# A change to a kernel

A Trainium2 kernel in Tile. Each change is traced through the code before it is run; then its result is given, and at the end why.

## The inputs

From the reference program:

~~~python
D_MODEL = 1024
BATCH = 1
SEQ = 1024
DEPTH = 1
DEC_BATCH = 8
DEC_SEQ = 8
PAST_LEN = 2048
PAGE_SIZE = 128
N_HEADS = 8
Q_LORA = 384
KV_LORA = 256
NOPE_DIM = 128
ROPE_DIM = 64
V_DIM = D_MODEL // N_HEADS
D_CONV = D_MODEL
CONV_W = 3
D_FF = 4 * D_MODEL
Q_BLOCK = 128
ROPE_THETA = 10000.0
EPS = 1e-6
ATTN_SCALE = (NOPE_DIM + ROPE_DIM) ** -0.5
IN_SPLITS = (Q_LORA, Q_LORA + KV_LORA, Q_LORA + KV_LORA + ROPE_DIM,
             Q_LORA + KV_LORA + ROPE_DIM + D_CONV,
             Q_LORA + KV_LORA + ROPE_DIM + 2 * D_CONV,
             Q_LORA + KV_LORA + ROPE_DIM + 3 * D_CONV)
D_IN = Q_LORA + KV_LORA + ROPE_DIM + 3 * D_CONV + 2 * D_MODEL
kernel_name = "hybrid_mla_shortconv_adaln_decoder_step"
_drawn_inputs = setup_inputs
def setup_inputs(seed: int = 0) -> dict:
    key = jax.random.key(seed)
    ks = jax.random.split(key, 24)
    n_pages = PAST_LEN // PAGE_SIZE
    n_used = DEC_BATCH * n_pages
    n_pool = (n_used * 5) // 4
    f32 = jnp.float32
    nrm = lambda k, s, sc: jax.random.normal(k, s, f32) * sc
    page_table = jax.random.permutation(ks[0], n_pool)[:n_used].reshape(DEC_BATCH, n_pages).astype(jnp.int32)
    return {
        "x_prompt": nrm(ks[1], (BATCH, SEQ, D_MODEL), 1.0),
        "x_sample": nrm(ks[2], (DEC_BATCH, DEC_SEQ, D_MODEL), 1.0),
        "cache_ckv": nrm(ks[3], (DEPTH, n_pool, PAGE_SIZE, KV_LORA), 1.0),
        "cache_krope": nrm(ks[4], (DEPTH, n_pool, PAGE_SIZE, ROPE_DIM), 1.0),
        "state_conv": nrm(ks[5], (DEPTH, DEC_BATCH, CONV_W - 1, D_CONV), 0.5),
        "page_table": page_table,
        "c_prompt": nrm(ks[6], (BATCH, D_MODEL), 1.0),
        "c_sample": nrm(ks[7], (DEC_BATCH, D_MODEL), 1.0),
        "w_ada": nrm(ks[8], (DEPTH, D_MODEL, 6 * D_MODEL), 0.5 * D_MODEL ** -0.5),
        "b_ada": nrm(ks[9], (DEPTH, 6 * D_MODEL), 0.02),
        "g_attn": 1.0 + nrm(ks[10], (DEPTH, D_MODEL), 0.02),
        "w_in": nrm(ks[11], (DEPTH, D_MODEL, D_IN), D_MODEL ** -0.5),
        "g_q": 1.0 + nrm(ks[12], (DEPTH, Q_LORA), 0.02),
        "w_q_b": nrm(ks[13], (DEPTH, Q_LORA, N_HEADS * (NOPE_DIM + ROPE_DIM)), Q_LORA ** -0.5),
        "g_kv": 1.0 + nrm(ks[14], (DEPTH, KV_LORA), 0.02),
        "w_kv_b": nrm(ks[15], (DEPTH, KV_LORA, N_HEADS * (NOPE_DIM + V_DIM)), KV_LORA ** -0.5),
        "conv_w": nrm(ks[16], (DEPTH, CONV_W, D_CONV), CONV_W ** -0.5),
        "w_o": nrm(ks[17], (DEPTH, D_MODEL, D_MODEL), D_MODEL ** -0.5),
        "g_mlp": 1.0 + nrm(ks[18], (DEPTH, D_MODEL), 0.02),
        "w_1": nrm(ks[19], (DEPTH, D_MODEL, D_FF), D_MODEL ** -0.5),
        "w_2": nrm(ks[20], (DEPTH, D_FF, D_MODEL), D_FF ** -0.5),
        "g_final": 1.0 + nrm(ks[21], (D_MODEL,), 0.02),
    }
def setup_inputs(seed=0):
    import zlib
    import numpy as np
    out = dict(_drawn_inputs(seed))
    spreads = {}
    factors = {'cache_ckv': 8.0,
     'cache_krope': 8.0,
     'g_q': 8.0,
     'w_q_b': 3.474,
     'g_kv': 2.911,
     'g_mlp': 6.673,
     'g_final': 7.713,
     'state_conv': 2.679}
    for name, (base, spread) in spreads.items():
        noise = np.random.default_rng([zlib.crc32(name.encode()), seed]).standard_normal(out[name].shape)
        drawn = base * np.exp(spread * noise) if base else spread * noise
        out[name] = __import__('jax').numpy.asarray(drawn.astype(out[name].dtype))
    for name, factor in factors.items():
        out[name] = (out[name] * factor).astype(out[name].dtype)
    return out
~~~

## The kernel

This version passes the check below. Parts that the changes do not touch are left out, as marked.

~~~python
from contextlib import ExitStack
import concourse.bass as bass
import concourse.tile as tile
from concourse import mybir
from concourse._compat import with_exitstack
from concourse.masks import make_identity
F32 = mybir.dt.float32
F32R = mybir.dt.float32r
I32 = mybir.dt.int32
AF = mybir.ActivationFunctionType
ALU = mybir.AluOpType
AX = mybir.AxisListType
PSUM = bass.MemoryType.PSUM
DRAM = bass.MemoryType.DRAM
P = 128
D = 1024
KT = D // P
TP = 1024
NSEQ = 8
NTOK = 8
# ... lines 21 to 29 stand in the diff
FF = 4096
NPG = 16
PAST = 2048
NEWK = PAST + NS
EPS = 1e-6
SCALE = (128 + 64) ** -0.5
PG = 2
BK, BV = 3, 3
NB = 13
RQ, RD = 2.5, 3.8
C_GA, C_GM, C_GF, C_GQ, C_GKV, C_CW, C_BADA = 0, 8, 16, 24, 27, 29, 53
NCV = 101
@with_exitstack
def hybrid_step(ctx, tc, xT, cT, wada, cvec, win, wqbs, wqn, wqr, wuk, wuv, wukT, wo, w1, w2,
# ... lines 44 to 46 left out
    def pool(**k):
        if k.get("space") != DRAM:
            k["reuse_waits"] = "tile"
        return tc.tile_pool(**k)
    def scope():
        return ctx.enter_context(ExitStack())
    const = ctx.enter_context(pool(name="const", bufs=1))
    dram = ctx.enter_context(pool(name="dram", bufs=1, space=DRAM))
    def bc(ap, n):
        return ap.unsqueeze(len(ap.shape)).broadcast_to(list(ap.shape) + [n])
    def f(ap):
        return ap.bitcast(F32)
    def split(h, l, src, eng=None):
        nc.scalar.copy(h, src)
        (eng or nc.vector).tensor_tensor(l, src, f(h), ALU.subtract)
    def seqs(ap):
        return ap.rearrange("p (b t) -> p b t", t=NTOK)
    cv = const.tile([P, NCV], F32, name="cv")
    pcc = scope()
# ... lines 66 to 72 left out
    nc.vector.memset(f(ones), 1.0)
    epsq = const.tile([P, 1], F32, name="epsq")
    nc.vector.memset(epsq, EPS)
    mod = const.tile([P, 24, 2, 10], F32, name="mod")
    cl = cc.tile([P, KT, 64], F32R, name="cl")
    A1 = cc.tile([P, KT, 10], F32, name="A1")
    A2 = const.tile([P, KT, 10], F32, name="A2")
    ga_d = dram.tile([NH, P, T], F32, name="ga_d")
    gbc_d = dram.tile([NH, P, T], F32, name="gbc_d")
    qa_d = dram.tile([P, 3, TP], F32, name="qa_d")
# ... lines 83 to 89 stand in the diff
        h = wp.tile([P, 1024], F32R, name="wh", tag="wh")
        l = wp.tile([P, 1024], F32R, name="wl", tag="wl")
        split(h[:, :n], l[:, :n], raw[:, :n], eng)
        return h, l
    def ones_sum(ps, ssum, wk, n):
        sh = wk.tile([P, 364], F32R, name="ssh", tag="ssh")
        sl = wk.tile([P, 364], F32R, name="ssl", tag="ssl")
        split(sh[:, :n], sl[:, :n], ssum)
        nc.tensor.matmul(ps[:, :n], ones, sh[:, :n], start=True, stop=False)
        nc.tensor.matmul(ps[:, :n], ones, sl[:, :n], start=False, stop=True)
    def rsqrt(r, ps, wk, n, C):
        y = wk.tile([P, 364], F32, name="rsy", tag="rsy")
        t = wk.tile([P, 364], F32, name="rst", tag="rst")
        nc.scalar.activation(y[:, :n], ps[:, :n], AF.Ln, bias=epsq, scale=1.0 / C)
        nc.scalar.activation(y[:, :n], y[:, :n], AF.Exp, scale=-0.5)
        nc.scalar.activation(t[:, :n], y[:, :n], AF.Square)
        nc.vector.scalar_tensor_tensor(t[:, :n], ps[:, :n], C * EPS, t[:, :n], ALU.add, ALU.mult)
        nc.vector.tensor_scalar(t[:, :n], t[:, :n], -0.5 / C, 1.5, ALU.mult, ALU.add)
        nc.vector.tensor_tensor(r, y[:, :n], t[:, :n], ALU.mult)
    def ada_load(wp, blk, eng=None):
        hs = []
        for q in range(2):
            h, l = load_w(wp, wada[blk, :, q * 1024:(q + 1) * 1024], 1024, eng if q else None)
            hs.append((h.rearrange("p (k n) -> p k n", k=4), l.rearrange("p (k n) -> p k n", k=4)))
        return hs
    def ada_mm(wk, mm, hs):
        ps = mm()
# ... lines 117 to 123 left out
        lo = wk.tile([10, 256], F32, name="adl", tag="adl", bufs=1)
        md = wk.tile([10, 256], F32, name="adm", tag="adm", bufs=1)
        nc.scalar.copy(lo, ps[32:42, :256])
        nc.vector.tensor_tensor(md, ps[0:10, :256], lo, ALU.add)
        return md
    def ada_fin(mm, blk, md):
# ... lines 130 to 132 left out
        b = cv[:, C_BADA + 2 * blk:C_BADA + 2 * blk + 2]
        nc.vector.tensor_tensor(mod[:, blk], pt[:, :20].rearrange("p (s c) -> p s c", s=2), bc(b, 10), ALU.add)
    def mod_split(uh, ul, x, r, A, B, c0, n, t, wk, pl=False):
        e = min(c0 + n, TP) - c0
        w = t[:, :e]
        nc.vector.scalar_tensor_tensor(w, x[:, :e], A[:, 0:1], r[:, :e], ALU.mult, ALU.mult)
        if pl:
            nc.scalar.activation(w, w, AF.Identity, bias=B[:, 0:1])
            split(uh[:, :e], ul[:, :e], w, nc.gpsimd)
        else:
            nc.scalar.activation(uh[:, :e], w, AF.Identity, bias=B[:, 0:1])
            nc.vector.scalar_tensor_tensor(ul[:, :e], w, B[:, 0:1], f(uh[:, :e]), ALU.add, ALU.subtract)
        if c0 + n > TP:
            s = wk.tile([P, NS], F32, name="mss", tag="mss")
            tt = nc.gpsimd.tensor_tensor
            tt(s, x[:, e:n], r[:, e:n], ALU.mult)
            tt(seqs(s), seqs(s), bc(A[:, 1:9], NTOK), ALU.mult)
            tt(seqs(s), seqs(s), bc(B[:, 1:9], NTOK), ALU.add)
            nc.scalar.copy(uh[:, e:n], s)
            tt(ul[:, e:n], s, f(uh[:, e:n]), ALU.subtract)
    uh, ul = [], []
    def ch_of(t, c0, n):
        return t[c0] if isinstance(t, dict) else t[:, c0:c0 + n]
    def mmk(ps, n, w, c0, k):
        a, b = w[0][:, k * P:(k + 1) * P], w[1][:, k * P:(k + 1) * P]
        h, l = ch_of(uh[k], c0, n), ch_of(ul[k], c0, n)
# ... lines 159 to 161 left out
    def mm24(ps, n, w, c0):
        for k in range(KT):
            mmk(ps, n, w, c0, k)
    pb = scope()
    upool = pb.enter_context(pool(name="upool", bufs=1))
    for k in range(KT):
        uh.append(upool.tile([P, T], F32R, name=f"uh{k}"))
        ul.append(upool.tile([P, T], F32R, name=f"ul{k}"))
    psm = pb.enter_context(pool(name="psm", bufs=4, space=PSUM))
    psx = pb.enter_context(pool(name="psx", bufs=1, space=PSUM, side="right"))
    wp = pb.enter_context(pool(name="wp", bufs=3))
    wk = pb.enter_context(pool(name="wk", bufs=2))
    gw = pb.enter_context(pool(name="gw", bufs=1))
    pdc = scope()
    dc = pdc.enter_context(pool(name="dc", bufs=1, side="right"))
# ... lines 177 to 184 left out
    convs = wk.tile([P, NH, 9, 2], F32, name="convs", bufs=1)
# ... lines 186 to 196 left out
    ssum = gw.tile([P, T], F32, name="ssum", tag="bz")
# ... lines 198 to 208 left out
    def half(i):
        if i < 14:
            hl = hls[i % 3]
        else:
            hl = hls[0] if i == 14 else [gw.tile([P, 1024], F32R, name="w15", tag=t) for t in ("vb", "bz")]
# ... lines 214 to 217 left out
    def rms_cols(dst, pt, wk, parts, n, C):
        st = list(range(0, n - P, P)) + [n - P]
# ... lines 220 to 226 left out
        nc.scalar.activation(r, r, AF.Exp, scale=-0.5)
# ... lines 228 to 237 left out
    nc.scalar.activation(sg, cin, AF.Exp, scale=-1.0)
# ... lines 239 to 246 left out
    sq = gw.tile([P, T], F32, name="sq", tag="vb")
# ... lines 248 to 262 left out
        ps = aux(("S", "tp")[k % 2])
# ... lines 264 to 274 left out
        for w, acc in zip(wq, accs):
# ... lines 276 to 286 left out
        for c0, n in CH:
# ... lines 288 to 294 left out
    def low_tile(kind, j, w, acc=None):
# ... lines 296 to 299 left out
        for ci, (c0, n) in enumerate(CH):
# ... lines 301 to 306 left out
            else:
                sq = wka.tile([P, 364], F32, name="lsq", tag="lsq")
# ... lines 309 to 324 left out
    for c0, n in CH:
        ps = mm()
# ... lines 327 to 354 left out
    st = wk.tile([P, NH, NSEQ, 2], F32, name="st", bufs=1)
# ... lines 356 to 369 left out
    def queries():
# ... lines 371 to 385 left out
        cs = rs[:, 0].unsqueeze(1).broadcast_to([64, NH, 32])
# ... lines 387 to 389 left out
        tt = nc.gpsimd.tensor_tensor
# ... lines 391 to 399 left out
        def put(dst, ps):
            src = ps.rearrange("p (h j s t) -> p s j h t", h=NH, s=2, t=NTOK)
# ... lines 402 to 414 left out
        pl = [aux("o"), aux("o2")]
# ... lines 416 to 440 left out
    def load_k(j, s, g):
        raw = ds.tile([P, PG, 384], F32, name="kraw", tag="kraw", bufs=BK)
# ... lines 443 to 450 left out
    def load_v(j, s, g):
        raw = ds.tile([P, PG, CL], F32, name="nraw", tag="nraw", bufs=BV)
# ... lines 453 to 470 left out
    def decode():
# ... lines 472 to 480 left out
        def p_t(Pp, g):
# ... lines 482 to 485 left out
            PT = ds.tile([P, PG, 4, 64], F32R, name="PT", tag="PT", bufs=2)
            src = pt[:, :PG * P].rearrange("p (g s n) -> p g s n", g=PG, s=2)
# ... lines 488 to 492 left out
        for j in range(4):
# ... lines 494 to 520 left out
            src = pt[:64, :P].rearrange("p (s n) -> p s n", s=2)
# ... lines 522 to 529 left out
            for g in range(NG_):
                PT = PTn
# ... lines 532 to 551 left out
            for c in range(2):
                src = pt[:, c * P:(c + 1) * P].rearrange("p (s h t) -> p h s t", s=2, h=NH)
# ... lines 554 to 573 left out
    NV = TP + 2 + NSEQ * (NTOK + 2)
    NZ = NV - 2
    def tail(c0, n):
        return min(c0 + n, TP) - c0
    def gate_tile(hd, i, w, sh):
        if i == 0:
            sh["vb"] = gw.tile([P, NV], F32, name="vb", tag="vb")
            sh["z"] = gw.tile([P, NV], F32, name="z", tag="z")
            sh["cg"] = gw.tile([P, T], F32, name="cg", tag="cg")
# ... lines 583 to 587 left out
        if i == 2:
            sh["bz"] = gw.tile([P, T], F32, name="bz", tag="bz")
        bz = sh.get("bz")
        for c0, n in CH:
# ... lines 592 to 617 left out
    def dense(first):
# ... lines 619 to 624 left out
        nxt, pend, sh = first, None, {}
        for p, (hd, i) in enumerate(items):
# ... lines 627 to 633 left out
            else:
                if i == 0:
                    sh = {}
# ... lines 637 to 644 left out
        for _ in side:
# ... lines 646 to 661 left out
    def load_s(src, n, tag, bufs):
        raw = wpc.tile([P, 512], F32, name="raw", tag="raw", bufs=2)[:, :n]
# ... lines 664 to 673 left out
    def load_t(pl, src, j):
        h = pl.tile([P, TP], F32R, name=f"lh{j}")
        l = pl.tile([P, TP], F32R, name=f"ll{j}")
        for a in (slice(0, 512), slice(512, 1024)):
            raw = wpc.tile([P, 512], F32, name="raw", tag="raw", bufs=2)
# ... lines 679 to 696 left out
    for _ in dn:
# ... lines 698 to 721 left out
    HB = 512
# ... lines 723 to 730 left out
    def u_rope(hp, c0):
# ... lines 732 to 734 left out
        ps = mmc() if hp else psS.tile([P, 2, 512], F32, name="S", tag="S")[:, 0]
# ... lines 736 to 738 left out
        cs = slice(c0, c0 + HB)
        nc.scalar.copy(stk[0][:64, cs], q[:64])
        nc.vector.tensor_tensor(stk[0][64:, cs], q[:64], f(stk[0][:64, cs]), ALU.subtract)
        nc.scalar.copy(stk[1][64:, cs], q[64:])
        nc.vector.tensor_tensor(stk[1][:64, cs], q[64:], f(stk[1][64:, cs]), ALU.subtract)
    def u_v(hp, kb2):
        vh, vl = vs[hp, kb2] = [wc.tile([P, 2, 256], F32R, name=x_, tag=x_, bufs=6) for x_ in ("vh", "vl")]
        wvh, wvl = w_p[hp][1]
        ps = mmc()
        for u in range(2):
            ks = slice((2 * kb2 + u) * P, (2 * kb2 + u + 1) * P)
            i = 0
            for c in range(2):
                w = slice(c * 256, c * 256 + 256)
# ... lines 753 to 756 left out
        split(vh.rearrange("p a n -> p (a n)"), vl.rearrange("p a n -> p (a n)"), ps)
    def tpc():
        return psm2.tile([P, 4, P], F32, name="tp", tag="tp")
    def u_qk(hd, which, c0):
        if (which, c0) == (0, 0):
            qk[hd] = [wc.tile([P, TP], F32R, name=x_, tag=x_) for x_ in ("qh", "ql", "kh", "kl")]
        h, l = qk[hd][2 * which:2 * which + 2]
        ps = mmc() if hd or which == 0 else tpc().rearrange("p a n -> p (a n)")
        if which == 0:
# ... lines 766 to 768 left out
        cs = slice(c0, c0 + HB)
        split(h[:, cs], l[:, cs], ps)
# ... lines 771 to 774 left out
    def s_tile(hd, i):
# ... lines 776 to 780 left out
        q_ = slice(i * P, (i + 1) * P)
        S = psS.tile([P, 2, 512], F32, name="S", tag="S")
        for e in reversed(range(ne)):
            cs = slice(e * w, (e + 1) * w)
            o = S[:, e, :w]
            nc.tensor.matmul(o, qh[:, q_], kh[:, cs], start=True, stop=False)
            nc.tensor.matmul(o, qh[:, q_], kl[:, cs], start=False, stop=False)
            nc.tensor.matmul(o, ql[:, q_], kh[:, cs], start=False, stop=False)
            nc.tensor.matmul(o, stk[:, q_], khh[:, cs], start=False, stop=False)
            nc.tensor.matmul(o, stk[:, q_], kll[:, cs], start=False, stop=True)
        dg = S[:, ne - 1, w - P:w]
        nc.vector.tensor_tensor(dg, dg, tri, ALU.add)
# ... lines 793 to 796 left out
        Pt = wc.tile([P, TP], F32, name="Pt", tag="Pt", bufs=3)
        sm = wc.tile([P, 1], F32, name="sm", tag="sm", bufs=3)
        nc.scalar.activation(Pt[:, :n].rearrange("p (e w) -> p e w", e=ne), sv, AF.Exp,
                             bias=mx, scale=SCALE, accum_out=sm)
        rc = wc.tile([P, 1], F32, name="rc", tag="rc", bufs=3)
        nc.vector.reciprocal(rc, sm)
        nc.scalar.mul(Pt[:, :n], Pt[:, :n], rc)
        return Pt
    def t_tile(i, Pt, PT):
        u = i % 2
        for b0 in range(0, i + 1, 4):
            nb = min(4, i + 1 - b0)
            if b0 // 4 >= len(PT):
                PT.append([wc.tile([P, 4, 256], F32R, name=x_, tag=x_, bufs=3) for x_ in ("PTh", "PTl")])
# ... lines 811 to 814 left out
            dst = slice(u * P, (u + 1) * P)
            split(h[:, :nb, dst], l[:, :nb, dst], tp[:, :nb])
    def av(hd, m, PT):
        cs = slice(m * 256, (m + 1) * 256)
        ga = wc.tile([P, 256], F32, name="ga", tag="ga")
        gb = wc.tile([P, 256], F32, name="gb", tag="gb", bufs=1)
        nc.sync.dma_start(ga, ga_d[hd, :, cs])
        nc.sync.dma_start(gb, gbc_d[hd, :, cs])
        v_ = slice((hd % 2) * P, (hd % 2) * P + P)
        o = mmc()
        nk = 2 * m + 2
        for b in range(nk):
            c0 = 0 if b < nk - 1 else P
            h, l = (t[:, b % 4, c0:] for t in PT[b // 4])
            vh, vl = (t[:, b % 2, v_] for t in vs[hd // 2, b // 2])
            nc.tensor.matmul(o[:, c0:256], vh, h, start=(b == 0), stop=False)
            nc.tensor.matmul(o[:, c0:256], vl, h, start=False, stop=False)
            nc.tensor.matmul(o[:, c0:256], vh, l, start=False, stop=(b == nk - 1))
# ... lines 833 to 840 stand in the diff
    first = units_pair(0)
# ... lines 842 to 860 stand in the diff
        w_p[hp] = w_pair(hp)
    fill = []
    Ps = {t: s_tile(0, t) for t in range(2)}
    PT, pend = [], None
    NT_ = NH * 8
    for t in range(NT_):
        hd, i = divmod(t, 8)
        if i == 0:
            if hd + 1 < NH:
                if hd:
# ... lines 871 to 874 left out
                if hd % 2 == 0 and hd + 2 < NH:
                    up_ = units_pair(hd // 2 + 1)
                    fill += up_[:2]
                    fill[1] = lambda u=fill[1], p=hd // 2 + 1: w_next(p, u)
                elif hd % 2 == 1:
                    fill += up_[2:4]
            else:
                papc.close()
                pwr.close()
                xlp = ctx.enter_context(pool(name="xlp", bufs=1, side="right"))
                pw = scope()
# ... lines 886 to 896 stand in the diff
                        if k < KT - 1:
# ... lines 898 to 904 stand in the diff
                        mds.append(ada_load(wpd, b + 1))
                    else:
                        wos.extend(load_w(wpd, wo[o]) for o in range(2))
                    md = ada_mm(wkd, mmc, cur)
                    fins.append(lambda: ada_fin(mmc, b, md))
                    if len(fins) > 1:
                        fins.pop(0)()
                def f_wo(o):
                    if fins:
                        fins.pop(0)()
                    wos.append(load_w(wpd, wo[(o + 2) % KT]))
                    ps = mmc()
                    mm24(ps, n0, wos[o], 0)
                    residual(o, ps, 0, 0, n0)
# ... lines 919 to 930 left out
        if i % 2 == 1:
            pend = (hd, i // 2, PT)
            PT = []
    av(*pend)
    for un in fill:
        un()
    pc.close()
    pcc.close()
    psm = ctx.enter_context(pool(name="psm3", bufs=8, space=PSUM))
    pup = scope()
    bfp = pup.enter_context(pool(name="bfp", bufs=1))
    xrp = pup.enter_context(pool(name="xrp", bufs=1))
# ... lines 943 to 982 stand in the diff
        nc.vector.scalar_tensor_tensor(t, ps[:, :n], D * EPS, t, ALU.add, ALU.mult)
        nc.vector.tensor_scalar(t, t, -0.5 / D, 1.5, ALU.mult, ALU.add)
# ... lines 985 to 1034 stand in the diff
        return raw
    def w_form(src):
# ... lines 1037 to 1123 stand in the diff
            tt_v(cols(H12, c), ga[c][:, :NC], cols(U2, c), ALU.add)
            act(H12, c)
        w = w_form(a22)
        for c in C2:
# ... lines 1128 to 1145 stand in the diff
    for p in range(NP_):
# ... lines 1147 to 1165 stand in the diff
        ch = chain[kk]
        if which == "a11":
            return w2_half(kk, 0, 0)
        if which == "a12":
            return w2_half(kk, 1, 0)
# ... lines 1171 to 1195 stand in the diff
            for kk in range(g, g + 4):
                pl = wfp if kk % 8 < 3 else wf2
                h, l = (pl.tile([P, 512], F32R, name=x_, tag=x_) for x_ in ("fh", "fl"))
                split(h, l, src_w(which, kk))
                ws.append((h, l))
                hs.append(h_form(name, kk))
            for (m, c), o in ps.items():
                for j in range(4):
                    a, a2 = (t[:, m * P:(m + 1) * P] for t in ws[j])
                    h, l = (cols(t, c) for t in hs[j])
# ... lines 1206 to 1256 stand in the diff
    for m in range(4):
        x_load(m, 1)
        for c in C2:
            residual(m, cols(V[m], c), 1, HT + c * NC, NC)
    down("s4", "b22", d3)
    pch.close()
# ... lines 1263 to 1279 stand in the diff
    nc.vector.tensor_tensor(dst, ps[:, :n], rt[:, 0], ALU.mult)
    for b in range(4):
        o = b ^ 1
        nc.vector.tensor_tensor(sw[o * 32:o * 32 + 32, :n], ps[b * 32:b * 32 + 32, :n],
                                rt[b * 32:b * 32 + 32, 1], ALU.mult)
    nc.gpsimd.tensor_tensor(dst, dst, sw[:, :n], ALU.add)
def _layout(i):
    import numpy as np
    def tiles(w, n):
        K, N = w.shape
        return w.reshape(K // P, P, N // n, n).transpose(2, 1, 0, 3).reshape(N // n, P, -1)
    def vec(v):
        return v.reshape(-1, P).T
    g = {k: np.asarray(v) for k, v in i.items()}
    a = {}
    x = np.concatenate([g["x_prompt"][0], g["x_sample"].reshape(NS, D)], 0)
    a["xT"] = x.T.reshape(KT, P, T).transpose(1, 0, 2)
    c = np.concatenate([g["c_prompt"], g["c_sample"], np.zeros((1, D), np.float32)], 0)
    a["cT"] = c.T.reshape(KT, P, 10).transpose(1, 0, 2)
# ... lines 1299 to 1309 left out
    qa, ckv, kr, bg, cg, xin, gA, gB = np.split(w, s[:-1], 1)
    per = [t[:, h * P:(h + 1) * P] for h in range(KT) for t in (cg, xin, bg, gB, gA)]
    a["win"] = tiles(np.concatenate([qa, ckv, kr, kr] + per, 1), P)
    qb = g["w_q_b"][0].reshape(QL, NH, 192)
# ... lines 1314 to 1317 left out
    kvb = g["w_kv_b"][0].reshape(CL, NH, 256)
# ... lines 1319 to 1321 left out
    a["wukT"] = uk.transpose(2, 1, 0).reshape(P, NH * CL)
    a["wo"] = tiles(g["w_o"][0], P)
    a["w1"] = tiles(g["w_1"][0], P)
# ... lines 1325 to 1334 left out
    pos = np.concatenate([np.arange(TP), np.tile(PAST + np.arange(NTOK), NSEQ)]).astype(f32)
    ang = (inv[:, None] * pos[None]).astype(np.float64)
    cs, sn = np.cos(ang).astype(f32), np.sin(ang).astype(f32)
    a["ropeT"] = np.stack([np.tile(cs, (4, 1)), np.concatenate([sn, -sn, sn, -sn], 0)], 1)
    a["ropeS"] = np.stack([cs[:, TP:].T, sn[:, TP:].T], 1)
# ... lines 1340 to 1342 left out
    k = np.arange(NS)
    dm = np.full((P, 4, NS), neg, f32)
# ... lines 1345 to 1354 left out
_ORDER = ["xT", "cT", "wada", "cvec", "win", "wqbs", "wqn", "wqr", "wuk", "wuv", "wukT", "wo", "w1", "w2",
          "ktab", "ntab", "state", "ptab", "ropeT", "ropeS", "triM", "decM"]
_OUTS = [("yT", (P, KT, T)), ("ckvT", (P, 2, T)), ("krT", (64, T)), ("convT", (P, NH, 9, 2))]
def kernel(**inputs):
# ... lines 1359 to 1364 left out
    for name in _ORDER:
        arr = lay[name]
        arrays[f"in_{name}"] = arr
        args.append(nc.dram_tensor(f"in_{name}", arr.shape, mybir.dt.from_np(arr.dtype), kind="ExternalInput").ap())
    for name, shape in _OUTS:
        args.append(nc.dram_tensor(f"out_{name}", shape, F32, kind="ExternalOutput").ap())
# ... lines 1371 to 1373 left out
    y = np.asarray(r["out_yT"]).transpose(2, 1, 0).reshape(T, D)
    ck = np.asarray(r["out_ckvT"]).transpose(2, 1, 0).reshape(T, CL)
# ... lines 1376 to 1382 left out
~~~

## The check

Each version is built for the chip and then run in the instruction-level simulator with its race detector on. The run must end, and the outputs must be finite and agree with the reference within bounds. A version can fail by a data race, a semaphore race, a deadlock, NaN or inf, wrong values, a read of memory that it has not written, or a refusal by the build. The simulator fills memory that was never written with NaN and refuses most reads of bytes that still belong to an earlier tile. Tile gives a tile its slot at its first write; tiles of one tag take their slots in the order in which the code first writes them, while other ready work may be reordered; a deadlock over slots is found when the kernel is built. The race detector takes semaphore waits and drains, with what follows from them, as order. Queue order serves between TensorE's matmuls and transposes, except in the row-tile case below; on another engine it does not order a compute instruction's write after an earlier compute instruction's read, whatever the distance. It also counts as data races, when nothing orders them, two engines on one PSUM bank and 32-partition quadrant, reads included; two matmuls from different row tiles of one tiling mode into one bank and quadrant; and two Pool instructions in which different Q7 cores both read or both write the same 16 partitions, the cores being counted from each operand's start partition. A wait on an engine's compute instruction covers its earlier compute instructions. Most reads of SBUF or PSUM bytes last written under another tensor's name are refused, padding included.

## Change 1, to the kernel above

~~~diff
--- before.py
+++ after.py
@@ -21,9 +21,9 @@
 NS = NSEQ * NTOK
 T = TP + NS
 CH = [(0, 364), (364, 362), (726, 362)]
+CW = [(0, 304), (304, 392), (696, 392)]
 HT = T // 2
 NC = HT // 2
-CD = [(0, NC), (NC, NC), (HT, NC), (HT + NC, NC)]
 NH = 8
 QL = 384
 CL = 256
@@ -83,7 +83,7 @@
     ckv_d = dram.tile([P, 2, TP], F32, name="ckv_d")
     kr_d = dram.tile([P, TP], F32, name="kr_d")
     mg_d = dram.tile([NH, P, T], F32, name="mg_d")
-    x1_d = dram.tile([KT, P, T], F32, name="x1_d")
+    x1_d = [[dram.tile([P, HT], F32, name=f"x1_d{k}_{s}") for s in range(2)] for k in range(KT)]
     def load_w(wp, src, n=1024, eng=None):
         raw = wp.tile([P, 1024], F32, name="raw", tag="raw", bufs=2)
         nc.sync.dma_start(raw[:, :n], src)
@@ -833,8 +833,8 @@
         mg = wc.tile([P, 256], F32, name="mg", tag="mg", bufs=1)
         nc.vector.tensor_tensor(mg, o[:, :256], ga, ALU.mult)
         nc.gpsimd.tensor_tensor(mg, mg, gb, ALU.add)
-        if hd == NH - 1 and m * 256 < NC:
-            e = min(256, NC - m * 256)
+        if hd == NH - 1 and m * 256 < CW[1][0]:
+            e = min(256, CW[1][0] - m * 256)
             a = slice(m * 256, m * 256 + e)
             split(uh[hd][0][:, a], ul[hd][0][:, a], mg[:, :e])
         nc.sync.dma_start(mg_d[hd, :, cs], mg)
@@ -842,19 +842,23 @@
     for un in first[:2] + units_head(0) + first[2:]:
         un()
     fins, wos, xh = [], [], []
-    def x_of(k, c0, n):
-        return xh[k][c0 // HT][:, c0 % HT:c0 % HT + n]
+    def pieces(c0, n):
+        for s in range(2):
+            a, b = max(c0, s * HT), min(c0 + n, (s + 1) * HT)
+            if a < b:
+                yield s, a - s * HT, a - c0, b - a
     def u_tiles(k, pl, c0, n):
         return [pl.tile([P, n], F32R, name=f"u{x_}{k}_{c0}", tag=f"u{x_}{k}_{c0}", bufs=1) for x_ in "hl"]
     def residual(k, ps, gsel, c0, n):
         g = mod[:, 16 + k, gsel]
-        e = tail(c0, n)
-        x = x_of(k, c0, n)
-        nc.vector.scalar_tensor_tensor(x[:, :e], ps[:, :e], g[:, 0:1], x[:, :e], ALU.mult, ALU.add)
-        if e < n:
-            t = wk.tile([P, NS], F32, name="rs_", tag="rs_", bufs=2)
-            nc.vector.tensor_tensor(seqs(t), seqs(ps[:, e:n]), bc(g[:, 1:9], NTOK), ALU.mult)
-            nc.gpsimd.tensor_tensor(x[:, e:], x[:, e:], t, ALU.add)
+        for s, a, o, m in pieces(c0, n):
+            x, p_ = xh[s][:, k, a:a + m], ps[:, o:o + m]
+            e = min(s * HT + a + m, TP) - s * HT - a
+            nc.vector.scalar_tensor_tensor(x[:, :e], p_[:, :e], g[:, 0:1], x[:, :e], ALU.mult, ALU.add)
+            if e < m:
+                t = wk.tile([P, NS], F32, name="rs_", tag="rs_", bufs=2)
+                nc.vector.tensor_tensor(seqs(t), seqs(p_[:, e:m]), bc(g[:, 1:9], NTOK), ALU.mult)
+                nc.vector.tensor_tensor(x[:, e:], x[:, e:], t, ALU.add)
     def w_next(hp, un=None):
         if un:
             un()
@@ -886,11 +890,11 @@
                 wpd = pw.enter_context(pool(name="wpd", bufs=4, side="right"))
                 pdd = scope()
                 w0 = pdd.enter_context(pool(name="w0", bufs=1, side="right"))
+                xh.append(xlp.tile([P, KT, HT], F32, name="xl"))
                 wkd = pdd.enter_context(pool(name="wkd", bufs=1, side="right"))
                 mds = [ada_load(wpd, 8 + NB)]
-                n0 = NC
+                n0 = CW[0][1]
                 for k in range(KT):
-                    xh.append([xlp.tile([P, HT], F32, name=f"xl{k}", tag=f"xl{k}")])
                     uh[k], ul[k] = [{0: t} for t in u_tiles(k, w0, 0, n0)]
                 def f_u(q):
                     for k in range(q, KT, 4):
@@ -898,7 +902,7 @@
                             raw = wkd.tile([P, n0], F32, name="mraw", tag="mraw", bufs=2)
                             nc.sync.dma_start(raw, mg_d[k, :, :n0])
                             split(uh[k][0], ul[k][0], raw)
-                        nc.sync.dma_start(xh[k][0], xT[:, k, :HT])
+                        nc.sync.dma_start(xh[0][:, k, :n0], xT[:, k, :n0])
                 def f_ada(b):
                     cur = mds.pop()
                     if b < 23:
@@ -943,40 +947,47 @@
     wk = pup.enter_context(pool(name="wk3", bufs=1))
     pmr = scope()
     upool = pmr.enter_context(pool(name="upool2", bufs=1))
+    wpe = pmr.enter_context(pool(name="wpe", bufs=2))
     mr = pmr.enter_context(pool(name="mr", bufs=2))
     tt_v, tt_g = nc.vector.tensor_tensor, nc.gpsimd.tensor_tensor
+    cr = CW[1][0]
+    C2 = range(2)
     def mm():
         return psm.tile([P, 512], F32, name="mm", tag="mm")
+    def behind(ins):
+        return tc.issue_after(ins.ins if hasattr(ins, "ins") else ins)
     for k in range(KT):
-        raw = mr.tile([P, T - NC], F32, name="mrest", tag="mrest")
-        nc.sync.dma_start(raw, mg_d[k, :, NC:])
-        for c0, n in CD[1:]:
+        raw = mr.tile([P, T - cr], F32, name="mrest", tag="mrest")
+        nc.sync.dma_start(raw, mg_d[k, :, cr:])
+        for c0, n in CW[1:]:
             uh[k][c0], ul[k][c0] = u_tiles(k, upool, c0, n)
-            split(uh[k][c0], ul[k][c0], raw[:, c0 - NC:c0 - NC + n])
+            split(uh[k][c0], ul[k][c0], raw[:, c0 - cr:c0 - cr + n])
+    xh.append(xrp.tile([P, KT, HT], F32, name="xr"))
     for k in range(KT):
-        xh[k].append(xrp.tile([P, HT], F32, name=f"xr{k}", tag=f"xr{k}"))
-        nc.sync.dma_start(xh[k][1], xT[:, k, HT:])
-    ssum = [wk.tile([P, HT], F32, name=f"ssum{i}") for i in range(2)]
+        nc.sync.dma_start(xh[0][:, k, cr:], xT[:, k, cr:HT])
+        nc.sync.dma_start(xh[1][:, k], xT[:, k, HT:])
+    ssum = [wk.tile([P, HT], F32, name=f"ssum{i}") for i in C2]
     def sq_acc(k, c0, n, eng, first):
-        a = ssum[c0 // HT][:, c0 % HT:c0 % HT + n]
-        if first:
-            nc.scalar.activation(a, x_of(k, c0, n), AF.Square)
-        else:
-            sq = wk.tile([P, NC], F32, name="sq2", tag="sq2", bufs=2)
-            nc.scalar.activation(sq, x_of(k, c0, n), AF.Square)
-            eng.tensor_tensor(a, a, sq, ALU.add)
+        for s, a, o, m in pieces(c0, n):
+            x, acc = xh[s][:, k, a:a + m], ssum[s][:, a:a + m]
+            if first:
+                nc.scalar.activation(acc, x, AF.Square)
+            else:
+                sq = wk.tile([P, 392], F32, name="sq2", tag="sq2", bufs=2)
+                nc.scalar.activation(sq[:, :m], x, AF.Square)
+                eng.tensor_tensor(acc, acc, sq[:, :m], ALU.add)
     def rs_of(last, c0, n):
         ps = mm()
         a = ssum[c0 // HT][:, c0 % HT:c0 % HT + n]
-        sh = wk.tile([P, NC], F32R, name="ssh", tag="ssh")
-        sl = wk.tile([P, NC], F32R, name="ssl", tag="ssl")
+        sh = wk.tile([P, NC], F32R, name="ssh", tag="ssh", bufs=2)
+        sl = wk.tile([P, NC], F32R, name="ssl", tag="ssl", bufs=2)
         split(sh, sl, a)
         nc.tensor.matmul(ps[:, :n], ones, sh, start=True, stop=False)
         nc.tensor.matmul(ps[:, :n], ones, sl, start=False, stop=not last)
         for i, s in enumerate(last):
             nc.tensor.matmul(ps[:, :n], f(ones), s, start=False, stop=(i == len(last) - 1))
-        y = wk.tile([P, NC], F32, name="rsy", tag="ssh")
-        t = wk.tile([P, NC], F32, name="rst", tag="ssl")
+        y = wk.tile([P, NC], F32, name="rsy", tag="ssh", bufs=2)
+        t = wk.tile([P, NC], F32, name="rst", tag="ssl", bufs=2)
         nc.scalar.activation(y, ps[:, :n], AF.Ln, bias=epsq, scale=1.0 / D)
         nc.scalar.activation(y, y, AF.Exp, scale=-0.5)
         nc.scalar.activation(t, y, AF.Square)
@@ -985,50 +996,87 @@
         nc.vector.tensor_tensor(a, y, t, ALU.mult)
     tc.keep_in_program_order(nc.scalar.preload_act_table_set("natural_log_exp_and_others"))
     for k in range(KT):
-        sq_acc(k, *CD[0], nc.gpsimd, k == 0)
+        sq_acc(k, *CW[0], nc.gpsimd, k == 0)
+    def wo_load(o, pl=None):
+        if pl is None:
+            return load_w(wpd, wo[o])
+        raw = wpd.tile([P, 1024], F32, name="raw", tag="raw", bufs=2)
+        nc.sync.dma_start(raw, wo[o])
+        h = pl.tile([P, 1024], F32R, name="wh", tag="wh")
+        l = pl.tile([P, 1024], F32R, name="wl", tag="wl")
+        split(h, l, raw)
+        return h, l
+    def mm24_last(ps, n, w, c0):
+        for k in range(KT):
+            a, b = w[0][:, k * P:(k + 1) * P], w[1][:, k * P:(k + 1) * P]
+            h, l = uh[k][c0], ul[k][c0]
+            nc.tensor.matmul(ps[:, :n], a, h, start=(k == 0), stop=False)
+            nc.tensor.matmul(ps[:, :n], a, l, start=False, stop=False)
+            ins = nc.tensor.matmul(ps[:, :n], b, h, start=False, stop=(k == KT - 1))
+        return ins
     def wo_tile(o, w, c0, n):
         ps = mm()
-        mm24(ps, n, w, c0)
+        ins = mm24_last(ps, n, w, c0)
         residual(o, ps, 0, c0, n)
-        sq_acc(o, c0, n, nc.gpsimd if o < KT - 1 else nc.vector, o == 0)
-    def wo_pass(q, chunks):
-        for o in range(KT):
-            if q * KT + o + 2 < 3 * KT:
-                wos.append(load_w(wpd, wo[(o + 2) % KT]))
-            for c0, n in chunks:
-                wo_tile(o, wos[q * KT + o], c0, n)
-    def u_norm(k, half):
-        x, r = xh[k][half], ssum[half]
-        nc.sync.dma_start(x1_d[k, :, half * HT:(half + 1) * HT], x)
-        A, B = A2[:, k], mod[:, 8 + k, 1]
+        sq_acc(o, c0, n, nc.vector, o == 0)
+        for s in C2:
+            if c0 < (s + 1) * HT <= c0 + n:
+                nc.sync.dma_start(x1_d[o][s], xh[s][:, o])
+        return ins
+    forms = {}
+    def form_of(pl, name):
+        forms[name] = [pl.tile([P, 4, HT], F32R, name=name + x_, tag=name + x_) for x_ in "hl"]
+    def form(name, src, q):
+        h, l = (t[:, q:q + 2] for t in forms[name])
+        split(h, l, src[:, q:q + 2])
+    def u_norm(half, q):
+        x, r = xh[half], ssum[half]
+        y = x[:, q:q + 4]
+        tt_v(y, y, r.unsqueeze(1).broadcast_to([P, 4, HT]), ALU.mult)
         e = HT if half == 0 else TP - HT
+        for k in range(q, q + 4):
+            nc.scalar.activation(x[:, k, :e], x[:, k, :e], AF.Identity,
+                                 scale=A2[:, k, 0:1], bias=mod[:, 8 + k, 1, 0:1])
         if e < HT:
-            s, tt = x[:, e:], tt_g
-            tt(s, s, r[:, e:], ALU.mult)
-            tt(seqs(s), seqs(s), bc(A[:, 1:9], NTOK), ALU.mult)
-            tt(seqs(s), seqs(s), bc(B[:, 1:9], NTOK), ALU.add)
-        w = x[:, :e]
-        nc.vector.scalar_tensor_tensor(w, w, A[:, 0:1], r[:, :e], ALU.mult, ALU.mult)
-        nc.scalar.activation(w, w, AF.Identity, bias=B[:, 0:1])
-    forms = {}
-    def form(pl, name, kk, src, eng=None):
-        hl = [pl.tile([P, HT], F32R, name=f"{name}{x_}{kk}", tag=f"{name}{x_}{kk}") for x_ in "hl"]
-        split(*hl, src, eng)
-        forms[name, kk] = hl
-    wo_pass(1, CD[1:2])
-    for c0, n in CD[:2]:
-        rs_of((), c0, n)
-    for k in range(KT):
-        u_norm(k, 0)
-        form(bfp, "b11" if k < 4 else "b21", k % 4, xh[k][0])
-    wo_pass(2, CD[2:])
+            s = y[:, :, e:].rearrange("p k (b t) -> p k b t", t=NTOK)
+            tt_v(s, s, bc(A2[:, q:q + 4, 1:9], NTOK), ALU.mult)
+            tt_v(s, s, bc(mod[:, 8 + q:12 + q, 1, 1:9], NTOK), ALU.add)
+    form_of(bfp, "b11")
+    w8 = {0: wos[KT], 1: wos[KT + 1]}
+    for o in (2, 3):
+        w8[o] = wo_load(o)
+    for o in (4, 5):
+        w8[o] = wo_load(o, wpe)
+    for o in (0, 1):
+        for c0, n in CW[1:]:
+            wo_tile(o, w8[o], c0, n)
+    for o in (6, 7):
+        w8[o] = wo_load(o)
+    for o in range(2, KT):
+        wo_tile(o, w8[o], *CW[1])
+    for o in range(2, KT):
+        ins = wo_tile(o, w8[o], *CW[2])
+        if o == 2:
+            with behind(ins):
+                for c in C2:
+                    rs_of((), c * NC, NC)
+            u_norm(0, 0)
+            for j in (0, 2):
+                form("b11", xh[0][:, :4], j)
+            u_norm(0, 4)
     pdd.close()
     pmr.close()
     pw.close()
     tfp = pup.enter_context(pool(name="tfp", bufs=1))
+    form_of(tfp, "b21")
+    for j in (0, 2):
+        form("b21", xh[0][:, 4:], j)
     pw1 = ctx.enter_context(pool(name="w1p", bufs=6, side="right"))
     wfp = ctx.enter_context(pool(name="wfp", bufs=3, side="right"))
-    p1p = ctx.enter_context(pool(name="p1p", bufs=2, side="right"))
+    LEAD = 3
+    psu = scope()
+    p1p = psu.enter_context(pool(name="p1p", bufs=LEAD, side="right"))
+    sp = psu.enter_context(pool(name="sp", bufs=1, side="right"))
     def w_half(src):
         raw = pw1.tile([P, 512], F32, name="raw", tag="raw")
         nc.sync.dma_start(raw, src)
@@ -1037,87 +1085,98 @@
         h, l = (wfp.tile([P, 512], F32R, name=x_, tag=x_) for x_ in ("fh", "fl"))
         split(h, l, src)
         return h, l
+    def cols(t, c):
+        return t[:, c * NC:(c + 1) * NC]
     def product(ps, w, b, c, first, last):
         cs = slice(c * NC, (c + 1) * NC)
         for kk in range(4):
             a, a2 = (t[:, kk * P:(kk + 1) * P] for t in w)
-            h, l = (t[:, cs] for t in forms[b, kk])
+            h, l = (t[:, kk, cs] for t in forms[b])
             nc.tensor.matmul(ps[:, :NC], a, h, start=(first and kk == 0), stop=False, skip_group_check=True)
             nc.tensor.matmul(ps[:, :NC], a, l, start=False, stop=False, skip_group_check=True)
-            nc.tensor.matmul(ps[:, :NC], a2, h, start=False, stop=(last and kk == 3), skip_group_check=True)
+            ins = nc.tensor.matmul(ps[:, :NC], a2, h, start=False, stop=(last and kk == 3), skip_group_check=True)
+        return ins
     def t_forms():
-        b11, b21 = [x[0] for x in xh[:4]], [x[0] for x in xh[4:]]
-        b12, b22 = [x[1] for x in xh[:4]], [x[1] for x in xh[4:]]
-        for c0, n in CD[2:]:
-            rs_of((), c0, n)
-        for kk in range(4):
-            u_norm(kk, 1)
-            u_norm(kk + 4, 1)
-            form(tfp, "b22", kk, b22[kk])
-            tt_v(b11[kk], b12[kk], b11[kk], ALU.subtract)
-            tt_g(b12[kk], b22[kk], b12[kk], ALU.subtract)
-            tt_v(b22[kk], b22[kk], b11[kk], ALU.subtract)
-            form(tfp, "t2", kk, b22[kk])
-        for kk in range(4):
-            form(tfp, "t1", kk, b11[kk])
-        for kk in range(4):
-            form(tfp, "t3", kk, b12[kk])
-        for kk in range(4):
-            tt_g(b21[kk], b21[kk], b22[kk], ALU.subtract)
-            form(tfp, "t4", kk, b21[kk])
+        b11, b21, b12, b22 = xh[0][:, :4], xh[0][:, 4:], xh[1][:, :4], xh[1][:, 4:]
+        for name in ("t2", "t1", "t3", "b22"):
+            form_of(tfp, name)
+        T2 = tfp.tile([P, 4, HT], F32, name="t2f", tag="t4h")
+        u_norm(1, 0)
+        u_norm(1, 4)
+        h_ = [slice(q, q + 2) for q in (0, 2)]
+        for s in h_:
+            tt_v(b12[:, s], b12[:, s], b11[:, s], ALU.subtract)
+            tt_v(T2[:, s], b22[:, s], b12[:, s], ALU.subtract)
+            form("t2", T2, s.start)
+        for s in h_:
+            form("t1", b12, s.start)
+        for s in h_:
+            tt_v(b11[:, s], T2[:, s], b11[:, s], ALU.subtract)
+            form("t3", b11, s.start)
+        for s in h_:
+            form("b22", b22, s.start)
+        for s in h_:
+            tt_v(b21[:, s], b21[:, s], T2[:, s], ALU.subtract)
+        form_of(tfp, "t4")
+        for s in h_:
+            form("t4", b21, s.start)
     NP_ = FF // P // 2
     h_d = {}
     def slot(q):
-        return (xlp if q < 8 else xrp).tile([P, HT], F32, name="slot", tag=f"xl{q}" if q < 8 else f"xr{q - 8}")
-    C2 = range(2)
-    def cols(t, c):
-        return t[:, c * NC:(c + 1) * NC]
+        return xh_up[q // 8][:, q % 8]
+    xh_up = list(xh)
+    def w_halves(t):
+        return [w_half(w1[t, :, q * 512:q * 512 + 512]) for q in range(2)]
     def up_left(p, st):
-        a11, a12 = st["u"] = [w_half(w1[2 * p, :, q * 512:q * 512 + 512]) for q in range(2)]
+        st["u"] = w_halves(2 * p)
         st["al"] = [mm() for _ in C2]
         st["p1"] = p1p.tile([P, HT], F32, name="p1", tag="p1")
-        w = w_form(a11)
+        w = w_form(st["u"][0])
         for c in C2:
-            product(st["al"][c], w, "b11", c, True, False)
+            ins = product(st["al"][c], w, "b11", c, True, False)
             nc.scalar.copy(cols(st["p1"], c), st["al"][c][:, :NC])
+        return ins
     def up_left2(p, st):
         w = w_form(st["u"][1])
         for c in C2:
             product(st["al"][c], w, "b21", c, False, True)
+    def act(H, c, src=None):
+        h = cols(H, c)
+        nc.scalar.activation(h, h if src is None else src, AF.Relu)
+        nc.scalar.activation(h, h, AF.Square)
     def up_rest(p, st, whole):
-        a11, a12 = st["u"]
-        a21, a22 = [w_half(w1[2 * p + 1, :, q * 512:q * 512 + 512]) for q in range(2)]
-        s1, s2, s3 = (slot(q + 8 * (p % 2))[:, :512] for q in range(3))
-        tt_g(s1, a21, a22, ALU.add)
-        tt_g(s2, s1, a11, ALU.subtract)
+        a11, a12 = st["u"] if whole else w_halves(2 * p)
+        a21, a22 = w_halves(2 * p + 1)
+        tt_s = tt_g if whole else tt_v
+        s1, s2, s3 = (sp.tile([P, 512], F32, name=x_, tag=x_) for x_ in ("s1", "s2", "s3"))
+        U2, U3, H11 = (slot(q) for q in ((8, 9, 10), (2, 3, 4))[p % 2])
+        H22, H12, H21, T1, T2, T3, T4 = (slot(q) for q in (11, 12, 13, 14, 15, 0, 1))
+        p1 = st["p1"]
+        tt_s(s1, a21, a22, ALU.add)
+        tt_s(s2, s1, a11, ALU.subtract)
+        if not whole:
+            for c in C2:
+                act(H11, c, st["al"][c][:, :NC])
         be, ga = [mm() for _ in C2], [mm() for _ in C2]
-        U2, U3 = slot(5), slot(6)
-        p1 = st["p1"]
-        H11, H21, H22, T1, T2, T3, T4, H12 = (slot(q) for q in (12, 13, 14, 3, 11, 15, 4, 7))
         w = w_form(s2)
         for c in C2:
             product(be[c], w, "t2", c, True, False)
             tt_v(cols(U2, c), be[c][:, :NC], cols(p1, c), ALU.add)
-        tt_g(s2, a12, s2, ALU.subtract)
+        tt_s(s2, a12, s2, ALU.subtract)
         w = w_form(s1)
         for c in C2:
             product(ga[c], w, "t1", c, True, False)
-        tt_g(s3, a11, a21, ALU.subtract)
+        tt_s(s3, a11, a21, ALU.subtract)
         w = w_form(s3)
         for c in C2:
             product(be[c], w, "t3", c, False, False)
             tt_v(cols(U3, c), be[c][:, :NC], cols(p1, c), ALU.add)
             tt_v(cols(H22, c), ga[c][:, :NC], cols(U3, c), ALU.add)
+            act(H22, c)
         if whole:
             up_left2(p, st)
-        def act(H, c, src=None):
-            h = cols(H, c)
-            nc.scalar.activation(h, h if src is None else src, AF.Relu)
-            tt_g(h, h, h, ALU.mult)
-        for c in C2:
-            act(H22, c)
-        for c in C2:
-            act(H11, c, st["al"][c][:, :NC])
+            for c in C2:
+                act(H11, c, st["al"][c][:, :NC])
         w = w_form(s2)
         for c in C2:
             product(ga[c], w, "b22", c, False, True)
@@ -1128,18 +1187,18 @@
             product(be[c], w, "t4", c, False, True)
             tt_v(cols(H21, c), be[c][:, :NC], cols(p1, c), ALU.add)
             act(H21, c)
-        for c in C2:
-            tt_v(cols(T1, c), cols(H12, c), cols(H11, c), ALU.subtract)
-            tt_g(cols(T3, c), cols(H22, c), cols(H12, c), ALU.subtract)
-            tt_v(cols(T2, c), cols(H22, c), cols(T1, c), ALU.subtract)
-            tt_v(cols(T4, c), cols(H21, c), cols(T2, c), ALU.subtract)
+        tt_v(T1, H12, H11, ALU.subtract)
+        tt_v(T3, H22, H12, ALU.subtract)
+        tt_v(T2, H22, T1, ALU.subtract)
+        tt_v(T4, H21, T2, ALU.subtract)
         for n_, t in (("b11", H11), ("b21", H21), ("b22", H22), ("t1", T1), ("t2", T2), ("t3", T3), ("t4", T4)):
             d = h_d[n_, p] = dram.tile([P, HT], F32, name=f"h_{n_}_{p}")
             nc.sync.dma_start(d, t)
-    LEAD = 2
     sts = [{} for _ in range(NP_)]
-    for p in range(LEAD):
-        up_left(p, sts[p])
+    ins = [up_left(p, sts[p]) for p in range(LEAD)][1]
+    with behind(ins):
+        for c in C2:
+            rs_of((), HT + c * NC, NC)
     for p in range(LEAD):
         up_left2(p, sts[p])
     t_forms()
@@ -1147,19 +1206,20 @@
         if p >= LEAD:
             up_left(p, sts[p])
         up_rest(p, sts[p], p >= LEAD)
+    psu.close()
     pup.close()
     pdn = scope()
     hfp = pdn.enter_context(pool(name="hfp", bufs=8))
     acp = pdn.enter_context(pool(name="acp", bufs=1))
     wk = pdn.enter_context(pool(name="wk4", bufs=1))
     wf2 = pdn.enter_context(pool(name="wf2", bufs=5))
-    xrp = pdn.enter_context(pool(name="xrq", bufs=1))
+    xop = pdn.enter_context(pool(name="xop", bufs=1))
     pch = scope()
     chp = pch.enter_context(pool(name="chp", bufs=1))
-    ssum = [wk.tile([P, HT], F32, name=f"ssum{i}") for i in C2]
+    ssum = [wk.tile([P, HT], F32, name=f"ssd{i}") for i in C2]
     p1, p5, U, V = ([acp.tile([P, HT], F32, name=f"{n_}_{m}") for m in range(4)] for n_ in ("p1", "p5", "uu", "vv"))
     chain = [chp.tile([P, 512], F32, name=f"ch{kk}") for kk in range(NP_)]
-    xh = [[None, None] for _ in range(KT)]
+    xh = [None, xop.tile([P, KT, HT], F32, name="xo")]
     def w2_half(kk, row, half):
         return w_half(w2[2 * kk + row, :, half * 512:half * 512 + 512])
     def src_w(which, kk):
@@ -1171,25 +1231,25 @@
         if which == "a22":
             return w2_half(kk, 1, 1)
         if which == "s1":
-            tt_g(ch, w2_half(kk, 0, 1), w2_half(kk, 1, 1), ALU.add)
+            tt_v(ch, w2_half(kk, 0, 1), w2_half(kk, 1, 1), ALU.add)
         elif which == "s2":
-            tt_g(ch, ch, w2_half(kk, 0, 0), ALU.subtract)
+            tt_v(ch, ch, w2_half(kk, 0, 0), ALU.subtract)
         elif which == "s4":
-            tt_g(ch, w2_half(kk, 1, 0), ch, ALU.subtract)
+            tt_v(ch, w2_half(kk, 1, 0), ch, ALU.subtract)
         else:
             t = w2_half(kk, 0, 0)
-            tt_g(t, t, w2_half(kk, 0, 1), ALU.subtract)
+            tt_v(t, t, w2_half(kk, 0, 1), ALU.subtract)
             return t
         return ch
     turn = [0]
     def h_form(name, kk):
         turn[0] += 1
-        raw = slot(turn[0] % 4)
+        raw = xh_up[0][:, turn[0] % 8]
         nc.sync.dma_start(raw, h_d[name, kk])
         hl = [hfp.tile([P, HT], F32R, name=f"g{x_}", tag=f"g{x_}") for x_ in "hl"]
         split(*hl, raw)
         return hl
-    def down(which, name, done):
+    def down(which, name, done, after=None):
         ps = {(m, c): mm() for c in C2 for m in range(4)}
         for g in range(0, NP_, 4):
             ws, hs = [], []
@@ -1206,51 +1266,53 @@
                     z, e = g == 0 and j == 0, g == NP_ - 4 and j == 3
                     nc.tensor.matmul(o[:, :NC], a, h, start=z, stop=False)
                     nc.tensor.matmul(o[:, :NC], a, l, start=False, stop=False)
-                    nc.tensor.matmul(o[:, :NC], a2, h, start=False, stop=e)
+                    ins = nc.tensor.matmul(o[:, :NC], a2, h, start=False, stop=e)
                 if g == NP_ - 4:
-                    done(m, c, o[:, :NC])
+                    done(m, c, o[:, :NC], ins)
+            if after and g == 0:
+                after(ins)
     def x_load(k, half):
-        t = xh[k][half] = xrp.tile([P, HT], F32, name=f"xo{k}", tag=f"xo{k}")
-        nc.sync.dma_start(t, x1_d[k, :, half * HT:(half + 1) * HT])
+        nc.sync.dma_start(xh[half][:, k], x1_d[k][half])
     def keep(ts):
-        return lambda m, c, ps: nc.scalar.copy(cols(ts[m], c), ps)
-    def d6(m, c, ps):
+        return lambda m, c, ps, ins: nc.scalar.copy(cols(ts[m], c), ps)
+    def d6(m, c, ps, ins):
         tt_v(cols(U[m], c), ps, cols(p1[m], c), ALU.add)
-        tt_g(cols(V[m], c), cols(U[m], c), cols(p5[m], c), ALU.add)
-    def late_sq(k, c0, first=False):
-        sq_acc(k, c0, NC, nc.gpsimd if k % 2 else nc.vector, first)
-        if k % 3 == 1:
-            x = x_of(k, c0, NC)
-            nc.scalar.mul(x, x, cv[:, C_GF + k:C_GF + k + 1])
+        tt_v(cols(V[m], c), cols(U[m], c), cols(p5[m], c), ALU.add)
     def f_out(c0, n):
-        r = ssum[c0 // HT][:, c0 % HT:c0 % HT + n]
+        s, a = c0 // HT, c0 % HT
         for k in range(KT):
-            o = x_of(k, c0, n)
-            if k % 3 == 1:
-                tt_g(o, o, r, ALU.mult)
-            else:
-                nc.vector.scalar_tensor_tensor(o, o, cv[:, C_GF + k:C_GF + k + 1], r, ALU.mult, ALU.mult)
+            o = xh[s][:, k, a:a + n]
+            nc.vector.scalar_tensor_tensor(o, o, cv[:, C_GF + k:C_GF + k + 1], ssum[s][:, a:a + n], ALU.mult, ALU.mult)
             nc.sync.dma_start(yT[:, k, c0:c0 + n], o)
-    def d3(m, c, ps):
+    def d3(m, c, ps, ins):
         c0 = HT + c * NC
         residual(m, ps, 1, c0, NC)
-        late_sq(m, c0, m == 0)
-    def d7(m, c, ps):
+        sq_acc(m, c0, NC, nc.vector, m == 0)
+    def d7(m, c, ps, ins):
         c0, u = HT + c * NC, cols(U[m], c)
         tt_v(u, ps, u, ALU.add)
         v = cols(p5[m], c)
-        tt_g(v, v, u, ALU.add)
+        tt_v(v, v, u, ALU.add)
         residual(4 + m, v, 1, c0, NC)
-        late_sq(4 + m, c0)
-    def d4(m, c, ps):
+        sq_acc(4 + m, c0, NC, nc.vector, False)
+    def d4(m, c, ps, ins):
         residual(4 + m, ps, 1, c * NC, NC)
-        late_sq(4 + m, c * NC, m == 0)
-    def d2(m, c, ps):
+        sq_acc(4 + m, c * NC, NC, nc.vector, m == 0)
+    sqs = {}
+    def d2(m, c, ps, ins):
         residual(m, ps, 1, c * NC, NC)
-        late_sq(m, c * NC)
-        if m == 3:
-            rs_of((), c * NC, NC)
-            f_out(c * NC, NC)
+        if m < 2:
+            sq_acc(m, c * NC, NC, nc.vector, False)
+        else:
+            sqs[m, c] = wk.tile([P, NC], F32, name="sql", tag="sql", bufs=4)
+            nc.scalar.activation(sqs[m, c], cols(xh[0][:, m], c), AF.Square)
+        if (m, c) == (2, 1):
+            with behind(ins):
+                rs_of((sqs[2, 0], sqs[3, 0]), 0, NC)
+            f_out(0, NC)
+        if (m, c) == (3, 1):
+            rs_of((sqs[2, 1], sqs[3, 1]), NC, NC)
+            f_out(NC, NC)
     down("a11", "b11", keep(p1))
     down("s1", "t1", keep(p5))
     down("s2", "t2", d6)
@@ -1263,17 +1325,20 @@
     for m in range(4):
         x_load(4 + m, 1)
     down("s3", "t3", d7)
-    xrp = pdn.enter_context(pool(name="xlq", bufs=1))
+    xlq = pdn.enter_context(pool(name="xlq", bufs=1))
+    xh[0] = xlq.tile([P, KT, HT], F32, name="xlo")
     for m in range(4):
         x_load(4 + m, 0)
         x_load(m, 0)
         for c in C2:
             residual(4 + m, cols(U[m], c), 1, c * NC, NC)
             residual(m, cols(p1[m], c), 1, c * NC, NC)
-    for c0, n in CD[2:]:
-        rs_of((), c0, n)
-        f_out(c0, n)
-    down("a22", "t4", d4)
+    def right_out(ins):
+        for c in C2:
+            with behind(ins):
+                rs_of((), HT + c * NC, NC)
+            f_out(HT + c * NC, NC)
+    down("a22", "t4", d4, right_out)
     down("a12", "b21", d2)
 def rope(nc, wk, dst, ps, rt, n):
     sw = wk.tile([P, 512], F32, name="rsw", tag="rsw", bufs=1)
~~~

### Trace

1. Hunks in order.
 - `CW` replaces `CD`: (0,304), (304,392), (696,392). `x1_d` becomes 16 DRAM tiles [P,544].
 - `av` splits merged columns below 304 for head 7.
 - `pieces` and `residual` address `xh[s][:, k]`. The sample add moves from Pool to Vector.
 - `xl` and `xr` become single [P,8,544] tiles. `n0` = 304.
 - `wpe` holds two `wo` tiles. `ssh` and `ssl` get 2 buffers, and `sq2` is 392 wide.
 - The wo loop, `u_norm` and `form` are rewritten for grouped slices. `b21` moves to `tfp`, and `t2f` shares tag `t4h`.
 - `LEAD` goes from 2 to 3, pool `sp` is new, and slots become slices.
 - `up_rest` and `act` are reordered and move off Pool.
 - `down` passes `ins` and gains `after`. `d2` uses `last`, and `right_out` runs inside `down("a22")`.

2. Chunks. 304+392+392 = 1088 = T. In `av`, m=0 gives e=256 and m=1 gives e=48, so `uh[7][0]` is filled to 304, its width. The remainder is loaded from column 304 as 784 columns and cut into two of 392.

3. `pieces`. (0,304) gives s=0, m=304. (304,392) gives s=0, a=304, o=0, m=240 and s=1, a=0, o=240, m=152. (696,392) gives s=1, a=152, m=392. In `residual`, e is 240 and 152 for the middle chunk, so no tail. For the last, e = 1024-696 = 328 and m-e = 64 = NS. In `d3` at 816, e = 208 and the tail is again 64.

4. Are all bytes of `xh` written before use? `f_u` loads `[:, k, :304]`. The later loop loads `cr:HT` and all of `xh[1]`. The store to `x1_d[o][s]` fires when 544 lies in (304,696] for s=0 and at 1088 for s=1, after the covering residuals. `ssum[0]` 0:304 is started by k=0. Then o=0 starts 304:544, `ssum[1]` 0:152 and 152:544. Nothing is left unfilled.

5. Weights. `wos[8]` and `wos[9]` are wo[0] and wo[1], because `f_wo` appends (o+2)%8. Tiles 2 and 3 fill the four `wpd` slots, and 4 and 5 go to `wpe`. Tiles 0 and 1 run both chunks before 6 and 7 are loaded, so their slots come free. All of 2..7 then stay resident for both passes.

6. `rs_of` for the left half follows o=2 of the last chunk. Every o has already finished CW[1] in the preceding loop, so `ssum[0]` is complete. Later tiles touch only `xh[1]` and `ssum[1]`, so normalising `xh[0]` in place does not corrupt a residual. The `x1_d` stores read it earlier, and Tile orders that write after the read.

7. `u_norm` gives (x·r)·A+B with A and B as [P,1] scale and bias. The sample part views [P,4,8,8] against `bc(A2[:, q:q+4, 1:9], NTOK)`. That is three free dimensions, and the Trainium skill gives `tensor_tensor` three-dimensional patterns with the partition count held apart. The values match the old formula.

8. `t_forms`. b12 becomes b12-b11 = T1, and T2 = b22-T1. b11 becomes T2-b11 = b22-b12, which is t3. b21-T2 is t4. `b11` and `b21` were split before these overwrites. `t2f` has its last read in the b21 subtraction, before `t4h` is first written, so the shared slot causes no cycle.

9. PSUM with LEAD=3 and 8 buffers. `al` takes 6 and the two `rs_of` tiles make 8. `be` and `ga` need 4: two come from `rs_of` and two from `al` of p=0, freed by `act(H11, c, st["al"][c])`, which now precedes the products when `not whole`. H11 is slot 10, which waits only for `t_forms`, and that needs no further bank. At p=1 and p=2 the same release happens. From p=3 there are 2+4.

10. `raw` has 6 slots and the lead loads six halves. `u[0]` frees after its split, `u[1]` after `up_left2`. `up_rest` reloads four through `w_halves`. No half is held for a later writer of its own tag.

11. Slots per p: 8,9,10 or 2,3,4, then 11..15,0,1. All are distinct. T1..T4 use the old identities, and every slice belongs to one named tile. Squares move to ScalarE, and nothing on Pool changes partitions between cores.

12. Space in the up phase, per partition in bytes: bfp 17408, xrp 17408, wk3 4352+4352+3136+512, tfp 104448, xlp 17408, w1p 12288, wfp 12288, p1p 6528, sp 6144. That is 206272. The printed constants (cv 404, ones about 512, epsq 4, mod 1920, A2 320) bring it to about 209432, against about 208 KiB. About 3.5 KB remains for constants in left-out lines, so it fits on what is printed. The wo phase comes to about 205.5 KB.

13. `down("a22", "t4", d4, right_out)`: after g=0 all eight banks are open, and `rs_of` asks for a ninth. Is that a deadlock? Its matmul cannot be placed until a bank is released by `d4` in the last group. The matmuls for g=4..12 need only weights, `hfp` tiles and their own banks, never `rs_of`, so they are other ready work and pass it. `behind` adds only an edge to an earlier instruction. The next `mm` writers, in `down("a12")`, come after it in code order, and `d4` touches `xh[0]` and `ssum[0]` only. `ssh` order is sh0, y0, sh1, y1, which closes no loop. The cost is lost overlap.

14. `d2`. Order is c outer, m inner, so at (2,1) both `sqs[2,0]` and `sqs[3,0]` exist, as do the c=1 ones at (3,1). `ssum[0]` holds k=4..7 and 0,1, and the two fp32 matmuls add 2 and 3 with stop on the last. `sql` has four buffers. Banks are free, since earlier tiles of this `down` are done.

15. Reload. `xh` is rebound to `[None, xo]`, and `xh[0]` is set after `pch.close()`, before `d4`. `xh_up` keeps the old list, and only `xh_up[0]`, in the still-open `xlp`, is used later. `ssd` is started by m==0 in `d3` and `d4`.

16. Weighing. No certain fault appears. The riskiest spots are the ninth bank in `right_out`, closed by the independence of the later groups, and the tight up-phase space. The forecast is a pass.

Verdict before the run: it passes the check (chance of passing: 75 in 100).

### Result

The version passed the check. It also gave the right result on a Trainium2 chip.

## Why change 1 passed

A near version deadlocked:

~~~text
DeadlockException: Deadlock detected!
Tile raw_13624 (needed by I-13625, InstDMACopy from kernel.py::1082) is waiting for a slot of tag 'raw' (without tag= or offset=, a tile's tag is its name) of pool 'w1p' (bufs=6); all of that tag's slots are held by raw_13346, raw_13348, raw_13383, raw_13385, raw_13420, raw_13422.
If the tiles on a line above must be live at the same time, raise bufs= for their tag or give some of them another tag.
  line 1434, in kernel: with tile.TileContext(nc, schedule_with_timeline_sim=True) as tc:
~~~

From that version to this one:

~~~diff
--- before.py
+++ after.py
@@ -1126,6 +1126,8 @@
         return xh_up[q // 8][:, q % 8]
     xh_up = list(xh)
+    def w_halves(t):
+        return [w_half(w1[t, :, q * 512:q * 512 + 512]) for q in range(2)]
     def up_left(p, st):
-        st["u"] = [w_half(w1[2 * p, :, q * 512:q * 512 + 512]) for q in range(2)]
+        st["u"] = w_halves(2 * p)
         st["al"] = [mm() for _ in C2]
         st["p1"] = p1p.tile([P, HT], F32, name="p1", tag="p1")
@@ -1144,6 +1146,6 @@
         nc.scalar.activation(h, h, AF.Square)
     def up_rest(p, st, whole):
-        a11, a12 = st["u"]
-        a21, a22 = [w_half(w1[2 * p + 1, :, q * 512:q * 512 + 512]) for q in range(2)]
+        a11, a12 = st["u"] if whole else w_halves(2 * p)
+        a21, a22 = w_halves(2 * p + 1)
         tt_s = tt_g if whole else tt_v
         s1, s2, s3 = (sp.tile([P, 512], F32, name=x_, tag=x_) for x_ in ("s1", "s2", "s3"))
~~~

The place where the near version broke is tag `raw` of `w1p`, which has `bufs=6`. With `LEAD = 3`, the calls of `up_left` load two halves each, so six slots fill before `up_rest` starts. `st["u"] = w_halves(2 * p)` keeps those tiles in hand.

The line that keeps it right is `a11, a12 = st["u"] if whole else w_halves(2 * p)`. For p = 0, 1, 2, `whole` is false, so the last readers of the lead tiles are the splits in `up_left` and `up_left2`. All six slots can come free before `up_rest` asks for its four.

The near version had `a11, a12 = st["u"]`. There `tt_s(s2, s1, a11, ALU.subtract)` still reads the old half, and `s1` needs `a21` and `a22`. The message shows it: `raw_13624` waits while `raw_13346` through `raw_13422`, six tiles, hold every slot. These are likely the three lead pairs, and the waiting tile is likely p = 0's `a21`; the message does not name them so. A slot returns only after its tile's last reader, and that reader lay behind a seventh load.

The kernel before change 1 had the same reading, protected by `LEAD = 2`: four lead halves plus two make six. The rule comes from the message and the code.

The trace in hindsight. The forecast was right. Step 10 decided it: lead halves free after their splits, and `up_rest` reloads four. Its closing words, "No half is held for a later writer of its own tag", are false as written: `a11` stays live across the load of `a21`, because `s2` needs `s1`. The true count is four live halves in one `up_rest`, within six slots. Step 1 is also too broad in saying that `up_rest` moves off Pool: `tt_s = tt_g if whole else tt_v` keeps `s1`, `s2` and `s3` there for p of 3 and above.

The other recounts hold: 206272 and 209432 bytes, the chunk edges, the eight banks at `LEAD = 3`. The passing run settles the doubts of step 12, whose total rested on left-out constants, and of step 13, where other groups had to be scheduled past the ninth bank request.

To carry over. When a change deepens a lead such as `LEAD`, count the tiles of each tag whose last read lies after the next load of that tag, and compare the lead's tiles plus all the loads that such a read waits for with `bufs`. Reloading inside the consumer ends the early tiles' lives sooner.
